# A change to a kernel

A Trainium2 kernel in raw Bass. Each change is traced through the code before it is run; then its result is given, and at the end why.

## The inputs

From the reference program:

~~~python
D_MODEL = 1024
BATCH = 1
SEQ = 512
DEPTH = 2
DEC_BATCH = 8
DEC_SEQ = 4
PAST_LEN = 4096
PAGE_SIZE = 128
POOL_WIDTH = 256
POOL_WINDOWS = (2, 4, 8, 16)
POOL_GROUPS = 4
POOL_GROUP_DIM = POOL_WIDTH // POOL_GROUPS
POOL_HIST = max(POOL_WINDOWS) - 1
CONV_WIDTH = 256
CONV_K = 31
CONV_HIST = CONV_K - 1
N_HEADS = 8
QK_NOPE = 64
QK_ROPE = 32
V_HEAD = 64
Q_LORA = 192
KV_LORA = 128
ROPE_BASE = 10000.0
Q_BLOCK = 128
SCONV_WIDTH = 256
SCONV_K = 3
SCONV_HIST = SCONV_K - 1
N_BRANCH = 4
IN_COLS = POOL_WIDTH + 2 * CONV_WIDTH + Q_LORA + KV_LORA + QK_ROPE + 3 * SCONV_WIDTH + N_BRANCH * D_MODEL
N_GROUPS = 4
EXPERTS_PER_GROUP = 4
N_EXPERTS = N_GROUPS * EXPERTS_PER_GROUP
TOP_K = 2
D_FF_EXPERT = 256
ALPHA = (2 * DEPTH) ** 0.25
BETA = (8 * DEPTH) ** -0.25
LN_EPS = 1e-5
RMS_EPS = 1e-6
kernel_name = 'hybrid_pool_conv_mla_shortconv_hmoe_step'
~~~

The reference program's inputs, by name, type and shape:

~~~text
x_prompt: float32 [1, 512, 1024]
x_sample: float32 [8, 4, 1024]
cache_ckv: float32 [2, 320, 128, 128]
cache_krope: float32 [2, 320, 128, 32]
state_pool: float32 [2, 8, 15, 256]
state_conv: float32 [2, 8, 30, 256]
state_sconv: float32 [2, 8, 2, 256]
page_table: int32 [8, 32]
ln1_g: float32 [2, 1024]
ln1_b: float32 [2, 1024]
ln2_g: float32 [2, 1024]
ln2_b: float32 [2, 1024]
w_in: float32 [2, 1024, 5984]
pool_w: float32 [2, 4, 64, 64]
pool_scale: float32 [2, 256]
conv_w: float32 [2, 31, 256]
conv_b: float32 [2, 256]
conv_ln_g: float32 [2, 256]
conv_ln_b: float32 [2, 256]
q_norm_g: float32 [2, 192]
kv_norm_g: float32 [2, 128]
w_uq: float32 [2, 192, 768]
w_uk: float32 [2, 128, 8, 64]
w_uv: float32 [2, 128, 8, 64]
sconv_w: float32 [2, 3, 256]
p_pool: float32 [2, 256, 1024]
p_conv: float32 [2, 256, 1024]
p_attn: float32 [2, 512, 1024]
p_sconv: float32 [2, 256, 1024]
w_o: float32 [2, 1024, 1024]
router_g: float32 [2, 1024, 4]
router_g_b: float32 [2, 4]
router_e: float32 [2, 1024, 16]
router_e_b: float32 [2, 16]
exp_w_gate: float32 [2, 16, 1024, 256]
exp_w_up: float32 [2, 16, 1024, 256]
exp_w_down: float32 [2, 16, 256, 1024]
~~~

## The kernel

This version passes the check below. Parts that the changes do not touch are left out, as marked.

~~~python
from contextlib import ExitStack
import concourse.bass as bass
from concourse import mybir
ALU = mybir.AluOpType
ACT = mybir.ActivationFunctionType
AX = mybir.AxisListType
F32 = mybir.dt.float32
I32 = mybir.dt.int32
P = 128
D = 1024
KD = D // P
SEQ = 512
DB = 8
DS = 4
HP = SEQ // 2
HS = DB * DS // 2
HN = HP + HS
# ... lines 18 to 20 left out
NPAGE = 32
POOLW, POOLH = 256, 15
CONVW, CONVK, CONVH = 256, 31, 30
NH, NOPE, ROPE, VH = 8, 64, 32, 64
QL, KVL = 192, 128
# ... lines 26 to 30 left out
SCALE = (NOPE + ROPE) ** -0.5
# ... lines 32 to 40 left out
LOADS = NPAGE // 8
# ... lines 42 to 49 left out
def due(k, sem, n):
    return sem, k.base.get(sem.num, 0) + n
class Chain:
    def __init__(self, k, engine, sem):
        self.k, self.engine, self.sem, self.n = k, engine, sem, 0
    def step(self, ins):
        ins.then_inc(self.sem, 1)
        self.n += 1
# ... lines 58 to 66 left out
    before = [p for p in range(pos) if p not in POS_SKIP]
# ... lines 68 to 196 left out
def projection(k, sp, l, pos):
    w, c = A_WIDTH[pos], A_COLUMN[pos]
    src = rows(k.d["w_in"], l, KD)
    if pos == POS_QK:
        both = slot(k, pos, KD, w + ROPE)
        sp.dma_start(both[:, :, 0:w], src[:, :, c:c + w]).then_inc(k.w_in[pos], 16)
        sp.dma_start(both[:, :, w:w + ROPE], src[:, :, C_KV + KVL:C_KV + KVL + ROPE]).then_inc(k.w_in[pos], 16)
# ... lines 204 to 210 left out
    for name, at, n in ROWS:
        queue.dma_start(k.prow[at:at + n, :], d[name][one].rearrange("a (c p) -> (a c) p", p=P)).then_inc(k.s_prm, 16)
    for at, lo, n, out in ((40, 0, P, 0), (41, P, QL - P, 0), (41, 0, 2 * P - QL, QL - P)):
# ... lines 214 to 225 left out
def project(k, l, n2):
    nc, d, ps = k.nc, k.d, k.ps
    @nc_block(nc)
    def _(block):
        @block.sync
        def _(sp):
# ... lines 232 to 237 left out
            for t, r in ((0, P), (1, QL - P)):
                src = d["w_uq"][one, t * P:t * P + r, :].rearrange("a p (h n) -> p (a h) n", h=NH)
                sp.dma_start(k.wuqn[0:r, t].rearrange("p (h n) -> p h n", h=NH), src[:, :, 0:NOPE]).then_inc(k.s_prm2, 16)
                sp.dma_start(k.wuqr[0:r, t].rearrange("p (h n) -> p h n", h=NH), src[:, :, NOPE:NOPE + ROPE]).then_inc(k.s_prm2, 16)
# ... lines 242 to 248 left out
            sp.dma_start(k.rbias[:, 0:NG], d["router_g_b"][one].broadcast_to([P, NG])).then_inc(k.s_prm2, 16)
            sp.dma_start(k.rbias[:, NG:NG + NE], d["router_e_b"][one].broadcast_to([P, NE])).then_inc(k.s_prm2, 16)
            sp.dma_start(d["new_pool_sample"][one, :, 0:POOLH - DS], d["state_pool"][one, :, DS:POOLH]).then_inc(k.s_kept, 16)
            sp.dma_start(d["new_conv_sample"][one, :, 0:CONVH - DS], d["state_conv"][one, :, DS:CONVH]).then_inc(k.s_kept, 16)
# ... lines 253 to 260 left out
        def _(act):
# ... lines 262 to 269 left out
            for u, (name, c, pos) in enumerate(A_UNITS):
# ... lines 271 to 273 left out
                src = ps[0:m, 2 * (n % 4):2 * (n % 4) + 2, 0:HN]
# ... lines 275 to 304 left out
        def _(pool):
# ... lines 306 to 311 left out
            pool.memset(k.qa[QL - P + ROPE:P, 1], 0.0).then_inc(k.a_zero, 1)
# ... lines 313 to 372 left out
        def _(dve):
# ... lines 374 to 382 left out
            for c in range(2):
                for src, sums, view, t in ((k.up_p[:, c], k.wp, prompt, POOLH + SEQ), (k.up_s[:, c], k.ws, sample, POOLH + DS)):
                    last, step, i = src, 1, 0
                    for _ in range((2, 4)[c]):
# ... lines 387 to 391 left out
                        keep = {(0, 0): 0, (0, 1): 64, (1, 2): 0, (1, 3): 64}.get((c, i))
# ... lines 393 to 440 left out
STEPS = 8
UNITS = 2 * STEPS
BUFS = 3
def load_cache(k, pool, s, which=range(4)):
    for b in which:
        c = (s % BUFS) * 4 + b
        row = (4 * (s // LOADS) + b) * LOADS + s % LOADS
        at = bass.IndirectOffsetOnAxis(ap=k.idx[:, row:row + 1], axis=0)
# ... lines 449 to 455 stand in the diff
def b_taken(engine, upto):
    return sum(name.endswith(engine) for name in B_UNITS[:upto])
def attend(k, l):
    nc, d, ps = k.nc, k.d, k.ps
    TURNS = 4 * 4
    S, T, O = 0, 4, 6
    def bank(name):
        return ps[:, 2 * (B_AT[name] % 4):2 * (B_AT[name] % 4) + 2, :]
    def both(name, m=P):
# ... lines 465 to 468 left out
    def _(block):
        @block.sync
        def _(sp):
# ... lines 472 to 475 left out
            for b in range(DB):
                h, r = b // 4, DS * (b % 4)
                for s, (out, a, z) in enumerate(((d["new_pool_sample"], POOLH - DS, POOLH), (d["new_conv_sample"], CONVH - DS, CONVH))):
                    sp.dma_start(out[one, b, a:z].rearrange("a t c -> (a t) c"), k.stail[r:r + DS, s, h, :]).then_inc(k.s_out, 16)
                sp.dma_start(d["new_sconv_sample"][one, b].rearrange("a t c -> (a t) c"), k.stail[r + DS - SCH:r + DS, 2, h, :]).then_inc(k.s_out, 16)
            sp.wait_ge(*due(k, k.b_A, b_taken("A", B_AT["ckvn"] + 1)))
            sp.wait_ge(*due(k, k.b_D, b_taken("D", B_AT["krn"] + 1)))
            for dst, full, part, w in ((d["new_ckv_prompt"], k.ckvn, None, KVL), (d["new_krope_prompt"], k.krn, None, ROPE)):
                for i in range(4):
                    sp.dma_start(dst[one, 0, i * P:(i + 1) * P].rearrange("a t c -> (a t) c"), full[:, i, :]).then_inc(k.s_out, 16)
            for dst, part in ((d["new_ckv_sample"], k.ckvs), (d["new_krope_sample"], k.krs)):
                for h in range(2):
# ... lines 488 to 496 stand in the diff
            for b in range(4):
                pool.wait_ge(*due(k, k.c_inr[b], 16))
                pool.wait_ge(*due(k, k.c_in[b], 16))
            for g in range(2):
                keys = prompt(k.krp[NOPE:HEADK])[:, None].broadcast_to([ROPE, 4, 2, HP])
                nc.gpsimd.tensor_copy(k.k96[NOPE:HEADK, 4 * g:4 * g + 4].rearrange("p n (h t) -> p n h t", h=2), keys).then_inc(k.b_kk, 1)
            pool.wait_ge(*due(k, k.b_kk, 2))
            for s in range(1, BUFS):
                for b in range(4):
                    load_cache(k, pool, s, [b])
                    pool.wait_ge(*due(k, k.c_in[s * 4 + b], 16))
        @block.scalar
        def _(act):
            s = nc.scalar
            def take(name):
                act.wait_ge(*due(k, k.b_mm, B_AT[name] + 1))
            def taken(ins):
                ins.then_inc(k.b_A, 1)
# ... lines 515 to 530 left out
            s.activation(k.sqc[:], k.yc[:], ACT.Square).then_inc(k.b_sq, 1)
# ... lines 532 to 534 left out
            taken(s.activation(k.rc[:], both("cvar"), ACT.Sqrt, scale=1.0 / CONVW, bias=k.eps[:, 0:1]))
            queries(2)
            queries(3)
            act.wait_ge(*due(k, k.b_z, 1))
            for c in range(2):
                s.activation(k.bb[:, c], k.yc[:, c], ACT.Silu, scale=k.prm[:, 36 + c:37 + c], bias=k.prm[:, 38 + c:39 + c]).then_inc(k.b_sq, 1)
# ... lines 541 to 546 stand in the diff
                    t = s.copy(k.k96[0:NOPE, 2 * i + e].rearrange("p (h n) -> p h n", h=2), bank(f"kn{i}")[NOPE * e:NOPE * e + NOPE, :, 0:HP])
                taken(t)
            take("vv1")
            taken(s.copy(k.vh[:, 2:4], bank("vv1")))
            take("ckvn")
            s.copy(k.ckvn[:], bank("ckvn")[:, 0, :].rearrange("p (i n) -> p i n", i=4))
            taken(s.copy(k.ckvs[0:HS], bank("ckvn")[0:HS, 1, 0:256].rearrange("p (i n) -> p i n", i=2)))
            for i in range(TURNS + 2):
                if i < TURNS:
# ... lines 556 to 558 left out
                    for e in range(2):
                        s.activation(k.prob[:, i % 3, e, 0:width(i)], ps[:, S + 2 * (i % 2) + e, 0:width(i)], ACT.Exp, bias=k.nm[:, i, e:e + 1],
                                     scale=k.rqp[:, i // 4:i // 4 + 1], accum_out=k.sm[:, i, e:e + 1]).then_inc(k.c_exp, 1)
                j = i - 2
                if j >= 0:
                    if j >= 1:
                        act.wait_ge(*due(k, k.c_v, j))
                    for e in range(2):
                        act.wait_ge(*due(k, k.c_t, 2 * j + e + 1))
                        s.copy(k.probT[:, e, 0:width(j)], ps[:, T + e, 0:width(j)]).then_inc(k.c_pt, 1)
        @block.vector
        def _(dve):
            ch = Chain(k, dve, k.b_chD)
            v = nc.vector
            def take(name):
                dve.wait_ge(*due(k, k.b_mm, B_AT[name] + 1))
            def taken(ins):
                ins.then_inc(k.b_D, 1)
# ... lines 577 to 582 left out
            dve.wait_ge(*due(k, k.b_D, 2))
# ... lines 584 to 591 left out
            v.tensor_copy(k.krnew[:], k.krp[:, :, HP:HN]).then_inc(k.b_kr, 1)
            dve.wait_ge(*due(k, k.b_A, b_taken("A", B_AT["qss"] + 1)))
            ch.step(v.reciprocal(k.rq[:], k.rq[:]))
            ch.settle()
            v.tensor_scalar(k.rqp[:], k.rq[:, 0:4], SCALE, None, ALU.mult).then_inc(k.b_qn, 1)
            v.tensor_scalar(k.nrq[:], k.rq[:, 0:4], -SCALE, None, ALU.mult).then_inc(k.b_qn, 1)
            dve.wait_ge(*due(k, k.b_A, b_taken("A", B_AT["kss"] + 1)))
# ... lines 599 to 601 left out
            dve.wait_ge(*due(k, k.b_A, b_taken("A", B_AT["cvar"] + 1)))
# ... lines 603 to 611 left out
            for t in range(2):
                take(f"rot{t}")
                taken(v.tensor_tensor((k.t1, k.t2)[t][:], both(f"rot{t}"), flat(k.sin), ALU.mult))
                dve.wait_ge(*due(k, k.b_D, b_taken("D", B_AT[f"qr{t}"] + 1)))
                ch.step(v.tensor_tensor(k.qr[:, t], k.qr[:, t], flat(k.cos), ALU.mult))
            take("ql")
            taken(v.tensor_tensor(k.qs.rearrange("p b (n t) -> p b n t", t=DS), bank("ql")[:, 0, 0:NH * 32].rearrange("p (n b t) -> p b n t", n=NH, t=DS),
                                  k.rq[:, 4:36].rearrange("p (b t) -> p b t", t=DS)[:, :, None, :].broadcast_to([P, DB, NH, DS]), ALU.mult))
            ch.settle()
            dve.wait_ge(*due(k, k.b_D, b_taken("D", B_AT["rot1"] + 1)))
# ... lines 622 to 631 left out
            ch.settle()
            take("vv0")
            taken(v.tensor_copy(k.vh[:, 0:2], bank("vv0")))
            take("krn")
# ... lines 636 to 647 stand in the diff
                n = 4 * qb
                ch.step(v.reciprocal(k.rs[:, n:n + 4], k.sm[:, n:n + 4]))
                ch.settle()
# ... lines 651 to 653 left out
                v.tensor_tensor(k.oq[:, qb % 2].rearrange("p (n c) -> p n c", c=VH), ps[:, O + qb % 2, :].rearrange("p (n c) -> p n c", c=VH),
                                k.rs[:, n:n + 4].rearrange("p i e -> p (i e)")[:, :, None].broadcast_to([P, NH, VH]), ALU.mult).then_inc(k.c_on, 1)
# ... lines 656 to 675 left out
        def _(pe):
            m = nc.tensor
            def buffer(name):
                u = B_AT[name]
                if u >= 4:
                    engine = B_UNITS[u - 4][-1]
                    pe.wait_ge(*due(k, k.b_A if engine == "A" else k.b_D, b_taken(engine, u - 3)))
            def made(ins):
                ins.then_inc(k.b_mm, 1)
# ... lines 685 to 710 left out
            pe.wait_ge(*due(k, k.b_sq, 1))
# ... lines 712 to 716 left out
            for t in range(2):
                pe.wait_ge(*due(k, k.b_D, b_taken("D", B_AT[f"qr{t}"] + 1)))
                halves(f"rot{t}", [(k.rot[:], k.qr[:, t])])
            buffer("ql")
            pe.wait_ge(*due(k, k.b_A, b_taken("A", B_AT["qn3"] + 1)))
            for h in range(NH):
                t = m.matmul(bank("ql")[:, 0, h * 32:(h + 1) * 32], k.wukT[0:NOPE, h, :], k.q96[0:NOPE, h, :, HP:HN], start=True, stop=True)
# ... lines 724 to 729 stand in the diff
                for h in range(2):
                    t = m.matmul(bank(f"kn{i}")[:, h, 0:HP], k.wuk[:, i * P:(i + 1) * P], k.ckvT[:, h, 0:HP], start=True, stop=True)
                made(t)
            for i in range(2):
                buffer(f"vv{i}")
# ... lines 735 to 755 left out
            pe.wait_ge(*due(k, k.b_A, b_taken("A", len(B_UNITS))))
            pe.wait_ge(*due(k, k.b_D, b_taken("D", len(B_UNITS))))
            pe.wait_ge(*due(k, k.b_kk, 2))
            def scores(i):
                qb, pair = i // 4, i % 4
                if i >= 2:
                    pe.wait_ge(*due(k, k.c_exp, 2 * (i - 1)))
                for e in range(2):
                    t = m.matmul(ps[:, S + 2 * (i % 2) + e, 0:width(i)], columns(k.q96[0:HEADK, 2 * pair + e], qb // 2, qb % 2),
                                 k.k96[0:HEADK, 2 * pair + e, 0:width(i)], start=True, stop=True)
                t.then_inc(k.c_s, 1)
            def values(j):
                qb, pair = j // 4, j % 4
                pe.wait_ge(*due(k, k.c_pt, 2 * j + 2))
                if qb >= 2 and pair == 0:
                    pe.wait_ge(*due(k, k.c_cc, qb - 1))
                for e in range(2):
                    n = 2 * pair + e
                    for b in range(qb + 1):
                        t = m.matmul(ps[:, O + qb % 2, n * VH:(n + 1) * VH], k.probT[:, e, b * P:(b + 1) * P], k.vh[:, b, n * VH:(n + 1) * VH],
                                     start=(b == 0), stop=(b == qb))
                t.then_inc(k.c_v, 1)
            def turn(j):
                for e in range(2):
                    pe.wait_ge(*due(k, k.c_exp, 2 * j + e + 1))
                    if j >= 1:
                        pe.wait_ge(*due(k, k.c_pt, 2 * j - 1 + e))
                    for b in range(j // 4 + 1):
                        t = m.transpose(ps[:, T + e, b * P:(b + 1) * P], k.prob[:, j % 3, e, b * P:(b + 1) * P], k.ident[:])
                    t.then_inc(k.c_t, 1)
# ... lines 786 to 790 left out
            for i in range(TURNS + 3):
                if i < TURNS:
                    scores(i)
                if 0 <= i - 3:
                    values(i - 3)
                if 0 <= i - 2 < TURNS:
                    turn(i - 2)
                if i % 4 == 0 and i >= 8:
                    block_turn(i // 4 - 2)
# ... lines 800 to 808 stand in the diff
        def _(sp):
            for x in k.prompt_sems:
                sp.sem_clear(x)
            sp.wait_ge(*due(k, k.d_pv, 2 * (STEPS - BUFS) + 2))
# ... lines 813 to 883 stand in the diff
                m.transpose(ps[:, MISC, 0:P], k.outs[:, h, :], k.ident[:]).then_inc(k.d_ft, 1)
            m.transpose(ps[:, MISC, 32:32 + HS], k.nmask[0:HS, 0:4].rearrange("p b q -> p (b q)"), k.ident[0:HS, 0:HS])
            for h in range(2):
# ... lines 887 to 895 stand in the diff
            t.then_inc(k.d_pnt, 1)
            pe.wait_ge(*due(k, k.d_pnc, 1))
            for h in range(2):
# ... lines 899 to 914 stand in the diff
            s = nc.scalar
# ... lines 916 to 946 stand in the diff
            for h in range(2):
                ch.step(v.tensor_tensor(k.sn[:, h, :], ps[:, MISC, h * HS:(h + 1) * HS], k.maskT[:], ALU.add))
            ch.settle()
            for h in range(2):
                ch.step(v.reduce_max(k.mxs[:, h, 0:1], k.sn[:, h, :], AX.X))
# ... lines 952 to 977 stand in the diff
                    dve.wait_ge(*due(k, k.d_o, u + 2))
                    v.tensor_scalar(k.outs[:, h, :], k.outs[:, h, :], k.sums[:, h, 0:1], None, ALU.mult).then_inc(k.d_fin, 1)
            def finish(h):
# ... lines 981 to 1004 stand in the diff
    d, tiles = k.d, BRANCH_TILES[b]
    pos = POS_BRANCH + 2 * (NB * mp + b)
    p = (d["p_pool"], d["p_conv"], d["p_attn"], d["p_sconv"])[b]
    fill(k, sp, pos, tiles, 256, rows(p, l, tiles)[:, :, 256 * mp:256 * mp + 256])
    c = C_GATE + b * D + 256 * mp
    fill(k, sp, pos + 1, KD, 256, rows(d["w_in"], l, KD)[:, :, c:c + 256])
def merge(k, l):
    nc, d, ps = k.nc, k.d, k.ps
    units = [(mp, b) for mp in range(4) for b in range(NB)]
    H = KD // 2
    A, B, C = ps[:, 0, 0:HN], ps[:, 1, 0:HN], ps[:, 2, 0:HN]
# ... lines 1016 to 1024 left out
    def sums(n):
# ... lines 1026 to 1030 left out
    def _(block):
# ... lines 1032 to 1038 left out
        def _(pe):
# ... lines 1040 to 1059 left out
            for n in range(len(units)):
# ... lines 1061 to 1073 left out
                product(A, a11, x11, True).then_inc(k.e_g, 1)
# ... lines 1075 to 1083 left out
                product(A, s2, t2, False).then_inc(k.e_g, 1)
# ... lines 1085 to 1093 left out
                product(A, s3, t3, False).then_inc(k.e_g, 1)
# ... lines 1095 to 1098 left out
                product(A, a22, t4, False).then_inc(k.e_g, 1)
# ... lines 1100 to 1106 left out
        def _(act):
            s = nc.scalar
            act.wait_ge(*due(k, k.e_cm, 1))
            s.copy(k.cc[:, :, :, HP:HN], ps[:, 7, 0:P].rearrange("p (i h n) -> p i h n", i=4, h=2)).then_inc(k.e_c, 1)
            for n in range(len(units)):
# ... lines 1112 to 1115 left out
                s.copy(p1, A).then_inc(k.e_k, 1)
# ... lines 1117 to 1119 left out
                s.copy(u2, A).then_inc(k.e_k, 1)
# ... lines 1121 to 1123 left out
                s.copy(u3, A).then_inc(k.e_k, 1)
# ... lines 1125 to 1129 left out
                s.activation(g[:, 1, 0], A, ACT.Sigmoid).then_inc(k.e_sg, 1)
# ... lines 1131 to 1204 left out
    for half in range(2):
# ... lines 1206 to 1213 left out
def norm_root(act, nc, k, s, i, r):
    act.wait_ge(*due(k, s.mv, i + 1))
    nc.scalar.activation(k.rn[0:r, i, 0:1], k.mv[0:r, i, 1:2], ACT.Sqrt, bias=k.eps[0:r, 0:1]).then_inc(s.sd, 1)
def norm_apply(act, nc, k, s, i, r, out=None):
    x = k.x1[0:r, i, :]
    act.wait_ge(*due(k, s.rs, i + 1))
    nc.scalar.activation(x if out is None else out, x, ACT.Identity, scale=k.rn[0:r, i, 0:1], bias=k.rn[0:r, i, 1:2]).then_inc(s.z, 1)
def experts(k, l, n1, n2):
    nc, d, ps = k.nc, k.d, k.ps
# ... lines 1223 to 1231 left out
        at = set_of(g) * WSET
# ... lines 1233 to 1240 left out
    def _(block):
        @block.sync
        def _(sp):
            one = bass.ds(l, 1)
            sp.wait_ge(*due(k, k.s_out, 16 * (3 + 3 * DB + 8 + 4)))
# ... lines 1246 to 1372 left out
        def _(pe):
# ... lines 1374 to 1437 left out
            def turn(t):
                pe.wait_ge(*due(k, k.g_in[t % 2], 16 * (t // 2 + 1)))
                if t >= 1:
                    pe.wait_ge(*due(k, k.m_xtc, t))
                x = k.xg[:, t % 2, :].rearrange("t (p k) -> t k p", k=KD)
                for f in range(KD):
                    i = m.transpose(ps[:, 4 + f // 4, (f % 4) * P:(f % 4 + 1) * P], x[:, f, :], k.ident[:])
                i.then_inc(k.m_xt, 1)
# ... lines 1446 to 1450 left out
            def gate_up(t):
# ... lines 1452 to 1458 left out
                for f in range(KD):
                    for r, g in parts(ORDER[t]):
                        i = m.matmul(ps[r, 6 + t % 2, :], k.xgT[:, t % 2, f, r], gate_up_of(g)[:, f], start=(f == 0), stop=(f == KD - 1),
                                     skip_group_check=True)
# ... lines 1463 to 1470 left out
            def down(t):
# ... lines 1472 to 1477 left out
                for j in range(2):
                    for half in range(2):
                        for r, g in parts(ORDER[t]):
                            i = m.matmul(ps[r, half, :], k.hT[:, t % 2, j, r], down_of(g)[:, j, 512 * half:512 * half + 512], start=(j == 0), stop=(j == 1),
                                         skip_group_check=True)
# ... lines 1483 to 1504 left out
        def _(act):
            s = nc.scalar
            def keep(i):
                c, r = TOKENS[i]
                act.wait_ge(*due(k, n1.t, i + 1))
                if i >= 2:
                    act.wait_ge(*due(k, k.m_lg, i - 1))
                s.copy(k.x1T[:, i % 2, :, 0:r].rearrange("p (b f) n -> p b f n", b=2),
                       ps[:, 4:6, :].rearrange("p b (f n) -> p b f n", f=4)[:, :, :, 0:r]).then_inc(n1.c, 1)
# ... lines 1514 to 1555 left out
            def turned(i, half=KD):
                c, r = TOKENS[i]
                act.wait_ge(*due(k, n2.t, i + 1))
                for f in range(half):
                    t = s.activation(flat[:, f, c:c + r], ps[:, 4 + 2 * (i % 2) + f // 4, (f % 4) * P:(f % 4) * P + r], ACT.Identity,
                                     scale=k.prm[:, f:f + 1], bias=k.prm[:, KD + f:KD + f + 1])
# ... lines 1562 to 1573 left out
        def _(dve):
            v = nc.vector
            ch = Chain(k, dve, k.m_chain)
            def step(ins):
                ch.step(ins)
                ch.settle()
# ... lines 1580 to 1582 left out
            v.tensor_reduce(k.brow[:], k.rb.rearrange("p f c -> p c f"), AX.X, ALU.add).then_inc(k.m_gr, 1)
# ... lines 1584 to 1674 left out
            for n in range(2):
                ch.settle()
                v.tensor_tensor(k.here[:, n], k.iota_p[:, None, :].broadcast_to([P, 5, P]),
                                k.sloti[:, n, :, None].broadcast_to([P, 5, P]), ALU.is_equal).then_inc(k.m_slot, 1)
# ... lines 1679 to 1700 left out
            def keep_out(t):
# ... lines 1702 to 1704 left out
                v.tensor_copy(k.out[:, t % 2, 512:D], ps[:, 1, :]).then_inc(k.m_yD, 1)
# ... lines 1706 to 1737 left out
def forget_caches(k, pool):
    for i in range(BUFS * 4):
        for s in (k.c_in[i], k.c_inr[i]):
            pool.wait_ge(*due(k, s, 16 * len(range(i // 4, STEPS, BUFS))))
# ... lines 1742 to 1750 left out
def build(nc, dram):
# ... lines 1752 to 1754 left out
    with ExitStack() as ctx:
# ... lines 1756 to 1758 left out
        k.ps = ctx.enter_context(nc.psum_tensor("ps", [P, 8, 512], F32))
# ... lines 1760 to 1765 left out
        k.ident, k.ones, k.rot = sb("ident", [P, P]), sb("ones", [P, P]), sb("rot", [P, P])
        k.rotrep, k.sel = sb("rotrep", [P, P]), sb("sel", [P, 4 * P])
# ... lines 1768 to 1775 left out
        k.fifth = sb("fifth", [P, 4352])
# ... lines 1777 to 1784 left out
        at = 0
        def take(*shape):
            nonlocal at
            size = 1
            for x in shape:
                size *= x
            assert at + size <= ARENA, (at, shape)
            t = arena[:, at:at + size]
            at += size
            if len(shape) == 1:
                return t
            names = "abcd"[:len(shape)]
            return t.rearrange(f"p ({' '.join(names)}) -> p {' '.join(names)}", **dict(zip(names, shape)))
        k.xin, k.xins = take(4, D), take(2, D)
        at = 0
# ... lines 1800 to 1802 left out
        shared = at
        k.wukT, k.t1, k.t2 = take(NH, P), take(2, HN), take(2, HN)
        at = shared
        k.lat = take(NH, 2, HS)
        at = shared
        k.oq = take(2, 512)
        at = shared + 4 * 2 * HN
        k.cc = take(4, 2, HN)
# ... lines 1811 to 1817 stand in the diff
        at = work + 3 * 2 * 512 + 2 * 512 + 4 * 32
        k.rqp, k.nrq, k.rq = take(4), take(4), take(36)
        at = queries + 4 * 2 * HN
        k.sqc, k.rk, k.rc = take(2, 2, HN), take(2, HN), take(2, HN)
        at = work - 2 * 2 * HN - DB * 32 - 2 * P - 2 * HS
        k.sqq = take(2, 2, HN)
        at = shared
# ... lines 1825 to 1831 left out
        k.kcat = take(3, 2, 2, HS)
        assert at <= work - 2 * 2 * HN - DB * 32 - 2 * P - 2 * HS
        at = early
        k.hpool, k.hconv, k.hsc, k.prow, k.crow = take(256), take(2, 256), take(256), take(P), take(256)
        at = work
# ... lines 1837 to 1847 stand in the diff
        k.merged, k.sg = take(KD, 2, HN), take(2, 2, 2, HN)
        k.part, k.spare, late = take(3, HN), take(4 * P), take(2, KD // 2, HN)
        at = queries
        early = take(2, KD // 2, HN)
        assert at <= queries + 4 * 2 * HN
        k.xsum = [early[:, 0], early[:, 1], late[:, 0], late[:, 1]]
        k.wsets = space[:, 0:WSETS * WSET]
        at = WSETS * WSET - STREAM
        k.lnp = take(2, D)
        assert at <= queries + 4 * 2 * HN
        at = queries + 4 * 2 * HN
        k.h, k.hT, k.sgf, k.out = take(2, FF), take(2, 2, P), take(2, FF), take(2, D)
        assert at <= queries + 4 * 2 * HN + KD * 2 * HN
        at = queries + 4 * 2 * HN
        k.cmp, k.here, k.into, k.sent = take(MORE, NE), take(2, 5, P), take(10, TILES), take(2, 5, 3, TILES)
        at = queries + 4 * 2 * HN + KD * 2 * HN
        k.x1 = take(5, D)
        at = queries + 4 * 2 * HN + 2 * FF + 2 * 2 * P + 2 * FF + 2 * D
# ... lines 1866 to 1870 left out
        k.both, k.addr, k.far, k.none = take(5, NE), take(5, NE), take(5, NE), take(MORE)
# ... lines 1872 to 1880 left out
        k.valid, k.before = sb("valid", [P, 5]), sb("before", [P, P])
# ... lines 1882 to 1899 left out
        def layer(name, count):
            k.per_layer.append((sem(name), count))
            return k.per_layer[-1][0]
        k.s_const, k.s_set, k.s_xt, k.s_xc, k.s_idx, k.s_rows, k.z_out = sem("s_const"), sem("s_set"), sem("s_xt"), sem("s_xc"), sem("s_idx"), sem("s_rows"), sem("z_out")
        k.s_x = [sem(f"s_x{i}") for i in range(5)]
# ... lines 1905 to 1920 stand in the diff
        k.m_ln, k.m_res, k.m_wo, k.m_wid = layer("m_ln", 32), layer("m_res", 160), layer("m_wo", 5), layer("m_wid", 1)
        k.m_tail = layer("m_tail", 1)
        k.m_gr, k.m_br = k.s_x[2], k.s_x[3]
        k.per_layer += [(k.m_gr, 1), (k.m_br, 1)]
        k.m_lg, k.m_r, k.m_ra, k.m_chain, k.m_hot = layer("m_lg", 5), layer("m_r", 2), layer("m_ra", 2), layer("m_chain", 107), layer("m_hot", 1)
        k.m_pos, k.m_slot, k.m_back, k.m_ids, k.m_ln2 = layer("m_pos", 1), layer("m_slot", 2), layer("m_back", 1), layer("m_ids", 1), sem("m_ln2")
# ... lines 1927 to 1935 left out
        k.c_in = [sem(f"c_in{i}") for i in range(BUFS * 4)]
        k.c_inr = [sem(f"c_inr{i}") for i in range(BUFS * 4)]
        k.pool_sems = k.c_in + k.c_inr
        assert [s.num for s in k.pool_sems] == list(range(k.c_in[0].num, k.c_in[0].num + len(k.pool_sems)))
# ... lines 1940 to 1944 left out
        n1.t, n1.c, n1.r, n1.st = layer("n1_t", 5), layer("n1_c", 5), layer("n1_r", 5), k.pool_sems[16]
# ... lines 1946 to 1973 left out
def constants():
# ... lines 1975 to 1977 left out
    half = np.concatenate([np.arange(HP), past + np.arange(HS) % DS])
# ... lines 1979 to 1981 left out
    rot, rotrep, sel = np.zeros((P, P), f), np.zeros((32, P), f), np.zeros((P, 4, P), f)
# ... lines 1983 to 2022 left out
~~~

## The check

Each version is built for the chip and then run in the instruction-level simulator with its race detector on. The run must end, and the outputs must be finite and agree with the reference within bounds. A version can fail by a data race, a semaphore race, a deadlock, NaN or inf, wrong values, a read of memory that it has not written, or a refusal by the build. The simulator fills memory that was never written with NaN and refuses most reads of bytes that still belong to an earlier tile.

## Change 1, to the kernel above

~~~diff
--- before.py
+++ after.py
@@ -449,7 +449,7 @@
         pool.indirect_dma_start(k.ckr[:, s % BUFS, b, :], None, k.kr_table, at).then_inc(k.c_inr[c], 16)
         pool.indirect_dma_start(k.ckv[:, s % BUFS, b, :], None, k.ckv_table, at).then_inc(k.c_in[c], 16)
 B_UNITS = (["krr:D", "kro:D", "qss:A", "kss:A", "cmean:D", "wuk:A", "qn0:A", "qn1:A", "cvar:A", "qn2:A", "qn3:A", "qr0:D", "qr1:D",
-            "rot0:D", "rot1:D", "ql:D", "mix0:A", "mix1:A"] + [f"kn{i}:A" for i in range(4)]
+            "rot0:D", "rot1:D", "ql:D", "mix0:A", "mix1:A", "qrep:A"] + [f"kn{i}:A" for i in range(4)]
            + ["vv0:D", "vv1:A", "ckvn:A", "krn:D", "qdr:D"])
 B_AT = {name.split(":")[0]: n for n, name in enumerate(B_UNITS)}
 HEADK = NOPE + ROPE
@@ -488,9 +488,7 @@
                     sp.dma_start(dst[one, 4 * h:4 * h + 4].rearrange("a b t c -> (a b t) c"), part[0:HS, h, :]).then_inc(k.s_out, 16)
         @block.gpsimd
         def _(pool):
-            pool.memset(k.qbd[:], 0.0).then_inc(k.b_zero, 1)
             load_cache(k, pool, 0)
-            pool.wait_ge(*due(k, k.b_zero, 1))
             pool.wait_ge(*due(k, k.b_kr, 1))
             pool.wait_ge(*due(k, k.b_ckv, 1))
             pool.wait_ge(*due(k, k.b_z, 1))
@@ -541,6 +539,8 @@
             for c in range(2):
                 take(f"mix{c}")
                 taken(s.activation(k.aa[:, c], both(f"mix{c}"), ACT.Identity, scale=k.prm[:, 32 + c:33 + c]))
+            take("qrep")
+            taken(s.copy(k.qrep[:, 0:4].rearrange("p (h c) b n -> p h (c b n)", h=2), bank("qrep")))
             for i in range(4):
                 take(f"kn{i}")
                 for e in range(2):
@@ -636,12 +636,8 @@
             v.tensor_copy(k.krn[:], bank("krn")[:, 0, 0:128].rearrange("p (i n) -> p i n", i=4)).then_inc(k.b_kr, 1)
             taken(v.tensor_copy(k.krs[0:HS], bank("krn")[0:HS, 1, 0:64].rearrange("p (i n) -> p i n", i=2)))
             take("qdr")
-            dve.wait_ge(*due(k, k.b_zero, 1))
-            for j in range(4):
-                r = slice(32 * j, 32 * j + 32)
-                src = bank("qdr")[r, 0, 0:256].rearrange("p (n h b t) -> p h b n t", n=NH, h=2, b=4)[:, :, j]
-                size = k.rq[r, 4:36].rearrange("p (h b t) -> p h b t", h=2, b=4)[:, :, j, None, :].broadcast_to([32, 2, NH, DS])
-                i = v.tensor_tensor(k.qbd[r, :, 32 * j:32 * j + 32].rearrange("p h (n t) -> p h n t", n=NH), src, size, ALU.mult)
+            i = v.tensor_tensor(k.qrep[:, 4].rearrange("p b (n t) -> p b n t", n=NH), bank("qdr")[:, 0, 0:256].rearrange("p (n b t) -> p b n t", n=NH, t=DS),
+                                k.rq[:, 4:36].rearrange("p (b t) -> p b t", t=DS)[:, :, None, :].broadcast_to([P, DB, NH, DS]), ALU.mult)
             taken(i)
             def block_out(qb):
                 dve.wait_ge(*due(k, k.c_exp, 8 * qb + 8))
@@ -724,6 +720,11 @@
             made(t)
             for c in range(2):
                 halves(f"mix{c}", [(k.poolw[:, c, :], k.pooled[:, c])])
+            buffer("qrep")
+            pe.wait_ge(*due(k, k.b_D, b_taken("D", B_AT["ql"] + 1)))
+            for c in range(4):
+                t = m.matmul(bank("qrep")[:, c // 2, (c % 2) * 256:(c % 2 + 1) * 256], k.sel[:, c * P:(c + 1) * P], k.qs.rearrange("p b n -> p (b n)"), start=True, stop=True)
+            made(t)
             pe.wait_ge(*due(k, k.b_ckv, 1))
             for i in range(4):
                 buffer(f"kn{i}")
@@ -800,9 +801,13 @@
             block_turn(3)
 def attend_sample(k, l):
     nc, ps = k.nc, k.ps
-    KR, S, PT, V, MISC = 2, 3, 5, 6, 7
+    PT, V, MISC = 4, 6, 7
+    BLOCKS = KVL // 32
+    KEYS = 8 * 32
     def quadrant(b):
         return slice(32 * b, 32 * b + 32)
+    def half_of(s):
+        return slice(KEYS * (s % 2), KEYS * (s % 2) + KEYS)
     @nc_block(nc)
     def _(block):
         @block.sync
@@ -813,71 +818,44 @@
             fill_branch(k, l, sp, 0, 0)
         @block.gpsimd
         def _(pool):
-            def line_up(u):
-                s, g = u // 2, u % 2
-                if g == 0:
-                    for b in range(4):
-                        pool.wait_ge(*due(k, k.c_inr[(s % BUFS) * 4 + b], 16 * (s // BUFS + 1)))
-                if u >= 2:
-                    pool.wait_ge(*due(k, k.d_krt, u - 1))
-                nc.gpsimd.tensor_copy(k.krl[:, g].rearrange("p j (b c) -> p b j c", b=4),
-                                      k.ckr[:, s % BUFS, :, g * P:(g + 1) * P].rearrange("p b (j c) -> p b j c", c=ROPE)).then_inc(k.d_krl, 1)
-            for u in range(4):
-                line_up(u)
             for s in range(BUFS, STEPS):
-                line_up(2 * s - 2)
                 pool.wait_ge(*due(k, k.d_pv, 2 * (s - BUFS) + 2))
                 load_cache(k, pool, s, range(0, 2))
-                line_up(2 * s - 1)
                 pool.wait_ge(*due(k, k.d_pv, 2 * (s - BUFS) + 3))
                 load_cache(k, pool, s, range(2, 4))
-            line_up(UNITS - 2)
-            line_up(UNITS - 1)
         @block.tensor
         def _(pe):
             m = nc.tensor
-            def turn(u):
-                s, g = u // 2, u % 2
-                if u >= 1:
-                    pe.wait_ge(*due(k, k.d_krc, u))
-                pe.wait_ge(*due(k, k.d_krl, u + 1))
+            def scores(s):
+                h = s // LOADS
+                pe.wait_ge(*due(k, k.d_kr, s + 1))
+                pe.wait_ge(*due(k, k.d_kc, 4 * s + 4))
+                if s >= 2:
+                    pe.wait_ge(*due(k, k.d_exp, s - 1))
+                for c in range(BLOCKS + 1):
+                    for i in range(4):
+                        for b in range(4):
+                            if c < BLOCKS:
+                                keys = k.kT[quadrant(i), s % 2, b, :].rearrange("p (j c n) -> p c j n", j=8, n=32)[:, c]
+                            else:
+                                keys = k.krT[s % 2][quadrant(i), b, :]
+                            t = m.matmul(ps[quadrant(b), i, half_of(s)], k.qrep[quadrant(i), c, 4 * h + b, :], keys,
+                                         start=(c == 0), stop=(c == BLOCKS), skip_group_check=True)
+                t.then_inc(k.d_s, 1)
+            def turn_probs(s, g):
+                pe.wait_ge(*due(k, k.d_exp, s + 1))
+                if s >= 1:
+                    pe.wait_ge(*due(k, k.d_ptc, 2 * s + g - 1))
                 for j in range(4):
-                    t = m.transpose(ps[:, KR, j * P:(j + 1) * P], k.krl[:, g, j, :], k.ident[:])
-                t.then_inc(k.d_krt, 1)
-                for b in range(4):
-                    if g == 0:
-                        pe.wait_ge(*due(k, k.c_in[(s % BUFS) * 4 + b], 16 * (s // BUFS + 1)))
-                    if u >= 1 or b >= 2:
-                        pe.wait_ge(*due(k, k.d_kcD if b % 2 else k.d_kcA, 2 * u + b // 2))
-                    for j in range(4):
-                        t = m.transpose(ps[:, b % 2, j * P:(j + 1) * P], k.ckv[:, s % BUFS, b, (4 * g + j) * P:(4 * g + j + 1) * P], k.ident[:])
-                    t.then_inc(k.d_kt, 1)
-            def scores(u):
-                pe.wait_ge(*due(k, k.d_krc, u + 1))
-                if u >= 2:
-                    pe.wait_ge(*due(k, k.d_exp, u - 1))
-                half = u // STEPS
-                m.matmul(ps[:, S + u % 2, :], k.qbd[:, half, :], k.krT[:, u % 2, :], start=True, stop=False, skip_group_check=True)
-                pe.wait_ge(*due(k, k.d_kcA, 2 * u + 2))
-                pe.wait_ge(*due(k, k.d_kcD, 2 * u + 2))
-                for b in range(4):
-                    t = m.matmul(ps[quadrant(b), S + u % 2, :], k.qs[:, 4 * half + b, :], k.kT[:, u % 2, b, :], start=False, stop=True, skip_group_check=True)
-                t.then_inc(k.d_s, 1)
-            def turn_probs(u):
-                pe.wait_ge(*due(k, k.d_exp, u + 1))
-                if u >= 1:
-                    pe.wait_ge(*due(k, k.d_ptc, u))
-                for j in range(4):
-                    t = m.transpose(ps[:, PT, j * P:(j + 1) * P], k.prob2[:, u % 2, j * P:(j + 1) * P], k.ident[:])
+                    t = m.transpose(ps[:, PT + g, j * P:(j + 1) * P], k.prob2[:, s % 2, (4 * g + j) * P:(4 * g + j + 1) * P], k.ident[:])
                 t.then_inc(k.d_pt, 1)
-            def values(u):
-                s, g = u // 2, u % 2
-                pe.wait_ge(*due(k, k.d_ptc, u + 1))
-                pe.wait_ge(*due(k, k.d_o, u + 1))
+            def values(s, g):
+                pe.wait_ge(*due(k, k.d_ptc, 2 * s + g + 1))
+                pe.wait_ge(*due(k, k.d_o, s + 1))
                 for j in range(4):
                     for b in range(4):
-                        t = m.matmul(ps[quadrant(b), V, 0:P], k.pT[:, u % 2, j, quadrant(b)], k.ckv[:, s % BUFS, b, (4 * g + j) * P:(4 * g + j + 1) * P],
-                                     start=(j == 0), stop=(j == 3), skip_group_check=True)
+                        t = m.matmul(ps[quadrant(b), V, 0:P], k.pT[:, g, j, quadrant(b)], k.ckv[:, s % BUFS, b, (4 * g + j) * P:(4 * g + j + 1) * P],
+                                     start=(g == 0 and j == 0), stop=(g == 1 and j == 3), skip_group_check=True)
                 t.then_inc(k.d_pv, 1)
             def finish(h):
                 pe.wait_ge(*due(k, k.d_fin, h + 1))
@@ -887,9 +865,8 @@
                 for b in range(4):
                     out = ps[quadrant(b), MISC, h * HS:(h + 1) * HS]
                     m.matmul(out, k.qs[:, 4 * h + b, :], k.ckvT[:, h, HP:HN], start=True, stop=False, skip_group_check=True)
-                    t = m.matmul(out, k.qbd[:, h, quadrant(b)], k.krnew[:, h, :], start=False, stop=True, skip_group_check=True)
+                    t = m.matmul(out, k.qrep[0:32, BLOCKS, 4 * h + b, :], k.krnew[0:32, h, :], start=False, stop=True, skip_group_check=True)
             t.then_inc(k.d_sn, 1)
-            turn(0)
             pe.wait_ge(*due(k, k.d_pn, 2))
             for h in range(2):
                 t = m.transpose(ps[0:HS, MISC, 2 * P + h * P:2 * P + (h + 1) * P], k.pn[:, h, :], k.ident[:])
@@ -899,16 +876,16 @@
                 for b in range(4):
                     t = m.matmul(ps[quadrant(b), V, h * P:(h + 1) * P], k.pnT[0:HS, h, quadrant(b)], k.ckvs[0:HS, h, :], start=True, stop=True, skip_group_check=True)
             t.then_inc(k.d_pvn, 1)
-            for u in range(UNITS):
-                scores(u)
-                if u >= 1:
-                    values(u - 1)
-                if u + 1 < UNITS:
-                    turn(u + 1)
-                turn_probs(u)
-                if u == STEPS + 1:
+            scores(0)
+            for s in range(STEPS):
+                if s + 1 < STEPS:
+                    scores(s + 1)
+                for g in range(2):
+                    turn_probs(s, g)
+                for g in range(2):
+                    values(s, g)
+                if s == LOADS:
                     finish(0)
-            values(UNITS - 1)
             finish(1)
         @block.scalar
         def _(act):
@@ -916,31 +893,33 @@
             act.wait_ge(*due(k, k.d_m, 2))
             for h in range(2):
                 s.activation(k.pn[:, h, :], k.sn[:, h, :], ACT.Exp, bias=k.nmx[:, h, 0:1], scale=SCALE, accum_out=k.sums[:, h, 0:1]).then_inc(k.d_pn, 1)
-            def keep(u):
-                for b in (0, 2):
-                    act.wait_ge(*due(k, k.d_kt, 4 * u + b + 1))
-                    if u >= 2:
-                        act.wait_ge(*due(k, k.d_s, u - 1))
-                    s.copy(k.kT[:, u % 2, b, :], ps[:, 0, :]).then_inc(k.d_kcA, 1)
-            keep(0)
-            for u in range(UNITS):
-                h, i = u // STEPS, u % STEPS
+            for u in range(STEPS):
+                h, i = u // LOADS, u % LOADS
                 act.wait_ge(*due(k, k.d_m, u + 3))
                 if u >= 2:
-                    act.wait_ge(*due(k, k.d_pt, u - 1))
-                s.activation(k.prob2[:, u % 2, :], ps[:, S + u % 2, :], ACT.Exp, bias=k.nmx[:, h, i + 1:i + 2], scale=SCALE,
-                             accum_out=k.sums[:, h, i + 1:i + 2]).then_inc(k.d_exp, 1)
+                    act.wait_ge(*due(k, k.d_pt, 2 * u - 2))
+                s.activation(k.prob2[:, u % 2, :].rearrange("p (j i n) -> p i j n", j=8, n=32), ps[:, 0:4, half_of(u)].rearrange("p i (j n) -> p i j n", n=32),
+                             ACT.Exp, bias=k.nmx[:, h, i + 1:i + 2], scale=SCALE, accum_out=k.sums[:, h, i + 1:i + 2]).then_inc(k.d_exp, 1)
                 s.activation(k.fade[:, h, i:i + 1], k.mxs[:, h, i:i + 1], ACT.Exp, bias=k.nmx[:, h, i + 1:i + 2], scale=SCALE).then_inc(k.d_fade, 1)
-                if u + 1 < UNITS:
-                    keep(u + 1)
-                act.wait_ge(*due(k, k.d_pt, u + 1))
-                if u >= 2:
-                    act.wait_ge(*due(k, k.d_pv, u - 1))
-                s.copy(k.pT[:, u % 2].rearrange("p j n -> p (j n)"), ps[:, PT, :]).then_inc(k.d_ptc, 1)
+                for g in range(2):
+                    act.wait_ge(*due(k, k.d_pt, 2 * u + g + 1))
+                    if u >= 1:
+                        act.wait_ge(*due(k, k.d_pv, 2 * u + g - 1))
+                    s.copy(k.pT[:, g].rearrange("p j n -> p (j n)"), ps[:, PT + g, :]).then_inc(k.d_ptc, 1)
         @block.vector
         def _(dve):
             ch = Chain(k, dve, k.d_chain)
             v = nc.vector
+            def turn(s):
+                if s >= 2:
+                    dve.wait_ge(*due(k, k.d_s, s - 1))
+                for b in range(4):
+                    dve.wait_ge(*due(k, k.c_inr[(s % BUFS) * 4 + b], 16 * (s // BUFS + 1)))
+                v.transpose(k.krT[s % 2].rearrange("p b n -> p (b n)"), k.ckr[:, s % BUFS].rearrange("p b n -> p (b n)")).then_inc(k.d_kr, 1)
+                for b in range(4):
+                    dve.wait_ge(*due(k, k.c_in[(s % BUFS) * 4 + b], 16 * (s // BUFS + 1)))
+                    v.transpose(k.kT[:, s % 2, b, :], k.ckv[:, s % BUFS, b, :]).then_inc(k.d_kc, 1)
+            turn(0)
             dve.wait_ge(*due(k, k.d_sn, 1))
             ch.step(v.tensor_copy(k.maskT[:], ps[:, MISC, 32:32 + HS]))
             ch.settle()
@@ -952,26 +931,18 @@
             ch.settle()
             for h in range(2):
                 v.tensor_scalar(k.nmx[:, h, 0:1], k.mxs[:, h, 0:1], -SCALE, None, ALU.mult).then_inc(k.d_m, 1)
-            def keep(u):
-                dve.wait_ge(*due(k, k.d_krt, u + 1))
-                if u >= 2:
-                    dve.wait_ge(*due(k, k.d_s, u - 1))
-                v.tensor_copy(k.krT[:, u % 2], ps[:, KR, :]).then_inc(k.d_krc, 1)
-                for b in (1, 3):
-                    dve.wait_ge(*due(k, k.d_kt, 4 * u + b + 1))
-                    v.tensor_copy(k.kT[:, u % 2, b, :], ps[:, 1, :]).then_inc(k.d_kcD, 1)
-            keep(0)
             dve.wait_ge(*due(k, k.d_pnt, 1))
             v.tensor_copy(k.pnT[0:HS].rearrange("p h n -> p (h n)"), ps[0:HS, MISC, 2 * P:4 * P]).then_inc(k.d_pnc, 1)
             dve.wait_ge(*due(k, k.d_pvn, 1))
             v.tensor_copy(k.outs[:].rearrange("p h n -> p (h n)"), ps[:, V, 0:2 * P]).then_inc(k.d_o, 1)
+            turn(1)
             def gather_values(u):
-                h, i = u // STEPS, u % STEPS
+                h, i = u // LOADS, u % LOADS
                 dve.wait_ge(*due(k, k.d_fade, u + 1))
-                dve.wait_ge(*due(k, k.d_pv, u + 1))
+                dve.wait_ge(*due(k, k.d_pv, 2 * u + 2))
                 dve.wait_ge(*due(k, k.d_o, u + 1))
                 v.scalar_tensor_tensor(k.outs[:, h, :], k.outs[:, h, :], k.fade[:, h, i:i + 1], ps[:, V, 0:P], ALU.mult, ALU.add).then_inc(k.d_o, 1)
-                if i == STEPS - 1:
+                if i == LOADS - 1:
                     ch.settle()
                     ch.step(v.reciprocal(k.sums[:, h, 0:1], k.sums[:, h, 0:1]))
                     ch.settle()
@@ -981,24 +952,24 @@
                 dve.wait_ge(*due(k, k.d_ft, h + 1))
                 v.tensor_copy(k.lat[:, :, h, :].rearrange("p n (b t) -> p b n t", t=DS),
                               ps[:, MISC, 0:P].rearrange("p (b n t) -> p b n t", b=4, n=NH)).then_inc(k.d_lat, 1)
-            for u in range(UNITS):
-                h, i = u // STEPS, u % STEPS
+            for u in range(STEPS):
+                h, i = u // LOADS, u % LOADS
                 dve.wait_ge(*due(k, k.d_s, u + 1))
-                ch.step(v.reduce_max(k.top[:, u:u + 1], ps[:, S + u % 2, :], AX.X))
+                ch.step(v.tensor_reduce(k.top[:, u:u + 1], ps[:, 0:4, half_of(u)], AX.XY, ALU.max))
                 ch.settle()
                 ch.step(v.tensor_tensor(k.mxs[:, h, i + 1:i + 2], k.mxs[:, h, i:i + 1], k.top[:, u:u + 1], ALU.max))
                 ch.settle()
                 v.tensor_scalar(k.nmx[:, h, i + 1:i + 2], k.mxs[:, h, i + 1:i + 2], -SCALE, None, ALU.mult).then_inc(k.d_m, 1)
                 if u >= 1:
                     gather_values(u - 1)
-                if u + 1 < UNITS:
-                    keep(u + 1)
+                if u + 2 < STEPS:
+                    turn(u + 2)
                 dve.wait_ge(*due(k, k.d_fade, u + 1))
                 ch.settle()
                 ch.step(v.scalar_tensor_tensor(k.sums[:, h, 0:1], k.sums[:, h, 0:1], k.fade[:, h, i:i + 1], k.sums[:, h, i + 1:i + 2], ALU.mult, ALU.add))
-                if u == STEPS + 1:
+                if u == LOADS + 1:
                     finish(0)
-            gather_values(UNITS - 1)
+            gather_values(STEPS - 1)
             finish(1)
 BRANCH_TILES = [2, 2, 4, 2]
 def fill_branch(k, l, sp, mp, b):
@@ -1811,7 +1782,8 @@
         queries = at
         at = shared + 4 * 2 * HN
         k.q96, k.k96 = take(NH, 2, HN), take(NH, 512)
-        k.vh, k.qs, k.qbd, k.krnew = take(4, 512), take(DB, 32), take(2, P), take(2, HS)
+        k.vh, k.qs, _, k.krnew = take(4, 512), take(DB, 32), take(2, P), take(2, HS)
+        k.qrep = k.fifth[:, 0:5 * DB * 32].rearrange("p (c b n) -> p c b n", c=5, b=DB)
         work = at
         k.qa, k.kva, k.sqk, k.qr = take(2, 2, HN), take(1, 2, HN), take(2, HN), take(2, 2, HN)
         k.krp, k.qrs = take(2, HN), take(2, 2, HS)
@@ -1837,11 +1809,15 @@
         k.prob, k.probT = take(3, 2, 512), take(2, 512)
         k.mx, k.nm, k.sm, k.rs = (take(16, 2) for _ in range(4))
         at = work
-        k.krT, k.prob2, k.pT, k.outs = take(2, 512), take(2, 512), take(2, 4, P), take(2, P)
-        k.pnT, k.maskT, k.sn, k.pn = take(2, P), take(HS), take(2, HS), take(2, HS)
-        k.mxs, k.nmx, k.sums, k.fade, k.top = take(2, 9), take(2, 9), take(2, 9), take(2, 8), take(UNITS)
+        kr1, k.prob2, k.pT = take(4, 256), take(2, 1024), take(2, 4, P)
+        k.mxs, k.nmx, k.sums, k.fade, k.top = take(2, 5), take(2, 5), take(2, 5), take(2, 4), take(STEPS)
         at = queries
-        k.kT, k.krl = take(2, 4, 512), take(2, 4, P)
+        k.kT = take(2, 4, 1024)
+        assert at <= work - DB * 32 - 2 * P - 2 * HS
+        at = shared + NH * 2 * HS
+        kr0, k.outs, k.pnT, k.maskT, k.sn, k.pn = take(4, 256), take(2, P), take(2, P), take(HS), take(2, HS), take(2, HS)
+        assert at <= shared + 4 * 2 * HN
+        k.krT = [kr0, kr1]
         k.ckv = stream[:, 0:BUFS * 4 * 8 * P].rearrange("p (s b n) -> p s b n", s=BUFS, b=4)
         k.ckr = stream[:, BUFS * 4 * 8 * P:BUFS * 4 * 10 * P].rearrange("p (s b n) -> p s b n", s=BUFS, b=4)
         at = queries + 4 * 2 * HN
@@ -1905,16 +1881,15 @@
         k.w_free = layer("w_free", 38)
         k.s_hist, k.s_prm, k.s_prm2, k.s_out, k.s_kept = layer("s_hist", 64), layer("s_prm", 224), layer("s_prm2", 224), layer("s_out", 624), layer("s_kept", 32)
         k.a_mm, k.a_evac, k.a_zero, k.a_done, k.a_chain = layer("a_mm", 19), layer("a_evac", 19), layer("a_zero", 5), layer("a_done", 2), layer("a_chain", 176)
-        k.b_mm, k.b_A, k.b_D, k.b_zero, k.b_sq = layer("b_mm", 27), layer("b_A", 16), layer("b_D", 11), layer("b_zero", 1), layer("b_sq", 3)
+        k.b_mm, k.b_A, k.b_D, k.b_sq = layer("b_mm", 28), layer("b_A", 17), layer("b_D", 11), layer("b_sq", 3)
         k.b_yc, k.b_z, k.b_qn, k.b_ckv, k.b_kr = layer("b_yc", 2), layer("b_z", 1), layer("b_qn", 2), layer("b_ckv", 1), layer("b_kr", 3)
         k.b_qr, k.b_kk, k.b_chD = layer("b_qr", 2), layer("b_kk", 2), layer("b_chD", 51)
         k.c_s, k.c_t, k.c_v, k.c_m, k.c_exp = sem("c_s"), sem("c_t"), sem("c_v"), sem("c_m"), sem("c_exp")
         k.c_on, k.c_pt, k.c_ct, k.c_cc = sem("c_on"), sem("c_pt"), sem("c_ct"), sem("c_cc")
-        k.d_sn, k.d_krt, k.d_krc, k.d_kt = layer("d_sn", 1), layer("d_krt", 16), layer("d_krc", 16), layer("d_kt", 64)
-        k.d_kcA, k.d_kcD, k.d_s, k.d_m, k.d_exp = layer("d_kcA", 32), layer("d_kcD", 32), layer("d_s", 16), layer("d_m", 18), layer("d_exp", 16)
-        k.d_fade, k.d_pt, k.d_ptc, k.d_pv, k.d_o = layer("d_fade", 16), layer("d_pt", 16), layer("d_ptc", 16), layer("d_pv", 16), layer("d_o", 17)
+        k.d_sn, k.d_kr, k.d_kc, k.d_s, k.d_m, k.d_exp = layer("d_sn", 1), layer("d_kr", 8), layer("d_kc", 32), layer("d_s", 8), layer("d_m", 10), layer("d_exp", 8)
+        k.d_fade, k.d_pt, k.d_ptc, k.d_pv, k.d_o = layer("d_fade", 8), layer("d_pt", 16), layer("d_ptc", 16), layer("d_pv", 16), layer("d_o", 9)
         k.d_pn, k.d_pnt, k.d_pnc, k.d_pvn, k.d_fin = layer("d_pn", 2), layer("d_pnt", 1), layer("d_pnc", 1), layer("d_pvn", 1), layer("d_fin", 2)
-        k.d_ft, k.d_lat, k.d_chain, k.d_krl = layer("d_ft", 2), layer("d_lat", 2), layer("d_chain", 55), layer("d_krl", 16)
+        k.d_ft, k.d_lat, k.d_chain = layer("d_ft", 2), layer("d_lat", 2), layer("d_chain", 31)
         k.e_cm, k.e_c, k.e_g, k.e_sg, k.e_p = layer("e_cm", 1), layer("e_c", 1), layer("e_g", 80), layer("e_sg", 64), layer("e_p", 32)
         k.e_mg, k.e_t = layer("e_mg", 32), layer("e_t", 24)
         k.e_k, k.e_a, k.e_s, k.e_x = layer("e_k", 48), layer("e_a", 48), layer("e_s", 64), layer("e_x", 4)
~~~

### Trace

1. The diff, in order.
- `B_UNITS` gains `qrep:A` at index 18; kn, vv, ckvn, krn and qdr move up one.
- Pool in `attend`: the qbd memset and the `b_zero` wait go.
- ACT: new copy `bank("qrep")` -> `k.qrep[:, 0:4]`. DVE: qdr now goes to `k.qrep[:, 4]`. PE: four `k.sel` matmuls.
- `attend_sample`: scores in banks 0-3 in halves of 256 columns, PT in 4 and 5, V in 6, MISC in 7. Eight steps replace sixteen units. PE key transposes become DVE `v.transpose`. `line_up` goes.
- ACT and DVE counts are redone, and the reduction runs over XY.
- Layout: qrep in `fifth`, larger kT, two krT buffers, moved outs/pnT/maskT/sn/pn. Semaphore totals change.

2. Unit order. PE makes mix1, qrep, kn0; ACT takes them in that order. With index 18, `bank("qrep")` is banks 4,5. `buffer` waits for unit 14 (rot1:D). kn0 at 19 uses banks 6,7 and waits for unit 15 (ql:D). There are 28 units: 17 A and 11 D, matching `b_mm` 28, `b_A` 17, `b_D` 11.

3. qrep contents. The sel matmuls write bank c//2, column (c%2)*256, and the copy `p (h c) b n -> p h (c b n)` reads that layout. `qs` is guarded by the `b_D` wait for ql. What `sel` holds is left out. Row 4 is written by one [P,8,8,4] product from `bank("qdr")`; only one input is PSUM, which VectorE allows. Do the other users of `fifth` touch columns 0:1280 meanwhile? Those lines are left out.

4. Key layout. A DVE transpose works in 32x32 blocks, so kT[32i+f, 128j+32c+n] is channel 32c+f of token 32i+n in column block j. `(j c n)` with c chosen gives 8x32 = 256 keys, equal to one half. krT gives 8x32 in order j,n. ACT writes prob2 as `(j i n)`, so column 128j+32i+n is the token on partition 32i+n of `ckv` block j. The values matmuls agree.

5. Row tiles. `keys` start at quadrant(i) and the output is bank i, so different row tiles never share a bank. Each bank x quadrant has one open group, c=0 to c=4. `start=True` for half 1 clears the bits of half 0, not its data, and half 0 needs no further adding. The new-key product has K=128 followed by K=32 in MISC, the two overlapping in array rows; `krnew[0:32]` was already the operand of block b=0.

6. Space. `queries` = shared+2176+2176 = shared+4352. `work` = shared+2176+4352+4096+2048+256+256+64 = shared+13248. kT ends at shared+4352+8192 = 12544, and the assert limit is 13248-576 = 12672. kr0 through pn: 256+1024+256+256+16+32+32 = 1872, at most 2176. The work area uses 1024+2048+1024+46 = 4142 columns, below the 4224 that attend takes there. Locations of ckvn, ckvs and krn, whose output DMAs may still be in flight, are left out.

7. Counts. PT+g: at s=1,g=0 PE waits `d_ptc` 1, the copy of (0,0). prob2: at u=2 ACT waits `d_pt` 2, both turns of step 0. pT: at u=1,g=1 it waits `d_pv` 2. V: values(s,0) waits `d_o` s+1, gather s-1 included. Chain: 3*8+7 = 31. `d_m` is 2+8 = 10 and `d_o` is 9.

8. Deadlock through loads? Step 3's blocks 2 and 3 wait for `d_pv` 3, which is values(1,0). DVE needs them in turn(3) during u=1. Values(1,0) needs scores(2), whose keys came from turn(2) at u=0; exp(1), whose `d_m` 4 was posted before turn(3); and `d_o` 2, from gather_values(0), also earlier. The last case, turn(7) at u=5, waits for values(5,0) likewise. finish(0) needs gather_values(3), done in DVE's u=4, and DVE's finish is at u=5. No cycle appears.

9. Buffer reuse. turn(2) overwrites kT slot 0 after `d_s` 1. The pool reloads ckv/ckr slot 0 after `d_pv` 2, and that follows DVE's transposes through `d_kc` and `d_s`. The removed `line_up` waits on `c_inr` are taken over by DVE's in `turn`.

10. Does anything separate PE's writes of banks 0-3 from reads of the other half? PE runs scores(0), then at once `scores(s + 1)` = scores(1). Its waits are `d_kr` 2 and `d_kc` 8; `if s >= 2` skips `d_exp`. DVE finishes turn(1) before its loop, so those are met. DVE then waits only for `d_s` 1 and runs `v.tensor_reduce(k.top[:, u:u + 1], ps[:, 0:4, half_of(u)], AX.XY, ALU.max)`, reading banks 0-3, columns 0:256, on all partitions. Meanwhile scores(1) writes banks 0-3, columns 256:512, in all quadrants. No wait runs in either direction between the two.

11. ACT too: exp(0) reads banks 0-3 after `d_m` 3, with scores(1) free to be still running through its 5*4*4 = 80 matmuls. In the middle, scores(4) waits `d_exp` 3, so exp(2) is past, but the reduction and exp of step 3 read the same four banks. At s=6, scores(7) meets step 6's readers likewise. The halves keep bytes apart, not banks.

12. Is disjointness within a bank enough? The Trainium skill's PSUM page says that two engines on one bank x quadrant at once raise `PSUM_COLLISION`, disjoint columns included, and that readers then get wrong data; it asks for guards by bank. The code before gave each unit its own score bank (`S + u % 2`), and its key turns split bank 0 to ACT and bank 1 to DVE.

13. DVE against ACT in banks 0-3: reduction u+1 comes after DVE's wait for `d_fade` u+1, issued on ACT after exp(u). An increment of a later ACT instruction stands in for exp's end, a lesser doubt. PT, V and MISC have no such cross-step sharing.

14. Weighing. Layout, arithmetic and waits for bytes hold where visible. The fault met first is the bank conflict between PE's scores(s+1) and DVE's reduction (then ACT's exp) of step s, from s=0 on. It is nearly certain in time, since PE starts scores(1) right behind scores(0) and 80 matmuls follow. The expected report is a PSUM bank conflict. What leaves room for a pass is a detector that compares bytes only.

Verdict before the run: it fails with a data race (chance of passing: 30 in 100).

### Result

The version failed with a data race.

~~~text
PsumBankConflict: PSUM bank conflict (core 0): PE WRITE(ps) and the earlier DVE READ(ps) both use PSUM bank 0, partitions 0-31, and nothing orders them: the earlier instruction is DVE instruction #322 and engine PE is only synchronized with DVE instructions through #321.
Prior Instruction I-3351 : DVE TensorReduce wait:S[d_s]>=1 out=[dt.float32@space_set+37478:[[37888, 128], [1, 1]]] in=[dt.float32@ps_set:[[4096, 128], [512, 4], [1, 256]]] op=AluOpType.max axis=AxisListType.XY  update:S[d_chain]++1
Current Instruction I-2262 :  PE Matmult wait:S[d_kc]>=8 out=[dt.float32@ps_set+256:[[4096, 32], [1, 256]]] in=[dt.float32@space_set+28576:[[37888, 32], [128, 8], [1, 32]], dt.float32@fifth_set:[[4352, 32], [1, 32]]] start_tensor_calc=True stop_tensor_calc=False tile_size=(32, 32) tile_position=(0, 0) 
~~~

## Trying a fix

Step 10 found this fault: DVE instruction #322 is the bank 0-3 `tensor_reduce`, and the PE `Matmult` at `ps_set+256` opens `scores(1)`, holding `d_kc` 8 only. A repair must order `scores(s)` behind both readers of step s-1; `d_exp` s does.

~~~diff
--- before.py
+++ after.py
@@ -831,6 +831,6 @@
                 pe.wait_ge(*due(k, k.d_kr, s + 1))
                 pe.wait_ge(*due(k, k.d_kc, 4 * s + 4))
-                if s >= 2:
-                    pe.wait_ge(*due(k, k.d_exp, s - 1))
+                if s >= 1:
+                    pe.wait_ge(*due(k, k.d_exp, s))
                 for c in range(BLOCKS + 1):
                     for i in range(4):
~~~

`d_exp` s follows exp(s-1), which waited for `d_m` s+2 and so for the reduction; PE then has both readers behind it. Exp(s-1) needs only `scores(s - 1)` and earlier turns and values, all ahead on PE, so no deadlock or count change appears. The next reduction is now ordered behind exp too. Left-out users of `fifth`, the contents of `sel` and output DMAs in flight could hide a second fault; a pass is somewhat likelier. Chance of passing: 64 in 100.

The patched version passed the check.

The pass confirms that the `d_exp` wait closes the conflict and that no further fault stops the check; the patched version was not run on a chip. The patch cures the fault. It gives up the overlap of `scores(s + 1)` with step s's reduction and exp, so the two halves no longer double-buffer.

Three corrections. "A repair must order" is too strong: the rule asks only that the accesses be kept apart, and holding the readers of step s-1 until `scores(s)` is done would also order them. "`d_kc` 8 only" is what the line of that instruction shows; `scores(1)` also waits for `d_kr` 2. "needs only": exp(s-1) also rests on DVE's `turn(s)` and its loads.

## Why change 1 failed

The deciding rule, from the Trainium skill's PSUM page, is order per bank and 32-partition quadrant; disjoint columns do not help. Before the change, alternating score banks through `S + u % 2` kept PE off the bank being read, and the wait for `d_exp` u-1 guarded its reuse. On a chip, overlapping accesses would raise `PSUM_COLLISION`, and the reader would mostly get wrong data.

The trace in hindsight. The verdict was right. Step 10 decided it with the exact pair and waits; step 12 gives the rule.

Step 5 is false in "`krnew[0:32]` was already the operand of block b=0": the earlier line passed `k.krnew[:, h, :]`, all 128 partitions, for every b. Only in effect did b=0 use rows 0:32, because the other rows of `k.qbd[:, h, quadrant(0)]` were zero.

Step 6 is false in "+64 = shared+13248" and "13248-576": `krnew` is `take(2, HS)` = 32 columns, so `work` is shared+13216 and the subtraction is 544. The two errors cancel, and the limit 12672 stands.

The result settles step 14's doubt about a detector that compares bytes only. Step 11's ACT conflict is real by the same rule, but the run stopped before it could be reported. In the patched version the new wait removes it, and also orders step 13's DVE-ACT pair: reduction u+1 needs `scores(u + 1)`, which now follows exp(u). Steps 3 and 6 left `sel`, `fifth` and some buffer locations unseen; the pass reports no fault there.

To carry over. When a change double-buffers PSUM by halves of a bank, check that any two accesses by different engines to the same bank and quadrant, reads included, are ordered one way or the other, whichever columns they touch. Start with the first trip that an `if s >= 2` guard skips.
